# A change to a kernel

A Trainium2 kernel in raw Bass. Each change is traced through the code before it is run; then its result is given, and at the end why.

## The inputs

From the reference program:

~~~python
D_MODEL = 1024
BATCH = 1
SEQ = 256
DEPTH = 1
RW_HEAD_DIM = 64
RW_WIDTH = D_MODEL // 2
RW_HEADS = RW_WIDTH // RW_HEAD_DIM
RW_DECAY_RANK = 64
RW_ICLR_RANK = 64
RW_GATE_RANK = 128
RW_GN_EPS = 64e-5
RET_QK_DIM = 64
RET_QK_WIDTH = D_MODEL // 2
RET_HEADS = RET_QK_WIDTH // RET_QK_DIM
RET_V_DIM = 2 * RET_QK_DIM
RET_V_WIDTH = RET_HEADS * RET_V_DIM
RET_CHUNK = 128
ROPE_BASE = 10000.0
RET_GN_EPS = 1e-5
D_FF = 2816
CONV_WIDTH = 3
RMS_EPS = 1e-6
RW_SIZES = (RW_WIDTH, RW_WIDTH, RW_WIDTH, RW_DECAY_RANK, RW_ICLR_RANK, RW_GATE_RANK)
RET_SIZES = (RET_QK_WIDTH, RET_QK_WIDTH, RET_V_WIDTH, RET_V_WIDTH)
RW_COLS = sum(RW_SIZES)
RET_COLS = sum(RET_SIZES)
IN_SIZES = (RW_COLS, RET_COLS, D_MODEL, D_MODEL)
IN_COLS = sum(IN_SIZES)
DEPTH_2 = 2
N_A_LAYERS = DEPTH_2 // 2
N_B_LAYERS = DEPTH_2 - N_A_LAYERS
SSM_EXPAND = 2
D_INNER = SSM_EXPAND * D_MODEL
SSM_HEAD_DIM = 64
SSM_HEADS = D_INNER // SSM_HEAD_DIM
SSM_GROUPS = 4
SSM_HPG = SSM_HEADS // SSM_GROUPS
def setup_inputs(seed=0):
    out = dict(first_inputs(seed))
    for name, value in second_inputs(seed + 1).items():
        if name != "x":
            out[name + "_2"] = value
    return out
def setup_inputs(seed=0):
    import zlib
    import numpy as np
    out = dict(_drawn_inputs(seed))
    spreads = {}
    factors = {'rw_w2': 8.0,
     'rw_lnx_b': 8.0,
     'ffn_conv_b': 6.115,
     'ssm_conv_b_2': 3.968,
     'kv_norm_w_2': 8.0,
     'k_norm_w_2': 8.0,
     'attn_norm_w_2': 8.0,
     'q_norm_w_2': 8.0,
     'attn_sinks_2': 34.393,
     'ple_norm_w_2': 8.0}
    for name, (base, spread) in spreads.items():
        noise = np.random.default_rng([zlib.crc32(name.encode()), seed]).standard_normal(out[name].shape)
        drawn = base * np.exp(spread * noise) if base else spread * noise
        out[name] = jnp.asarray(drawn.astype(out[name].dtype))
    for name, factor in factors.items():
        out[name] = (out[name] * factor).astype(out[name].dtype)
    return out
~~~

## The kernel

This version passes the check below. Parts that the changes do not touch are left out, as marked.

~~~python
from contextlib import ExitStack
import numpy as np
import concourse.bass as bass
from concourse import mybir
F32 = mybir.dt.float32
F32R = mybir.dt.float32r
I32 = mybir.dt.int32
ALU = mybir.AluOpType
ACT = mybir.ActivationFunctionType
AX = mybir.AxisListType
P = 128
D = 1024
KT = D // P
T = 256
NEG = -1.0e30
# ... lines 16 to 32 left out
    before = np.where(col > row, 0.0, NEG)
# ... lines 34 to 45 left out
RW = (6, 2, 3, 0, 1, 4, 5)
def weight_units():
    out = []
    def turned(name, w, c0, cols, first=0):
        for j in range(first, cols // 256):
            out.append((f"{name}{j}", w, 0, KT, c0 + 256 * j, 256))
    def rows(name, w, c0):
        for half in range(2):
            out.append((f"{name}.{half}", w, 4 * half * P, 4, c0, 512))
# ... lines 55 to 115 left out
def build(nc, io, out, where, ncols):
    ctx = ExitStack()
    with ctx:
# ... lines 119 to 121 left out
        def sem(name):
            if name not in sems:
                sems[name] = ctx.enter_context(nc.semaphore(name))
            return sems[name]
# ... lines 126 to 130 left out
        cols = sb("cols", [P, 512])
# ... lines 132 to 134 left out
        postw = sb("postw", [P, D])
        rowp = sb("rowp", [P, 64 + 64 + 16 + 32 * 3])
        h = sb("h", [P, 2, D])
        xT = (sb("xT_upper", [P, KT, T], F32R), sb("xT_lower", [P, KT, T], F32R))
# ... lines 139 to 141 left out
        arena = sb("arena", [P, ARENA])
# ... lines 143 to 158 left out
        def sm(at, *shape):
            n = int(np.prod(shape))
            v = small[:, at:at + n]
            if len(shape) == 2:
                v = v.rearrange("p (a b) -> p a b", a=shape[0])
            if len(shape) == 3:
                v = v.rearrange("p (a b c) -> p a b c", a=shape[0], b=shape[1])
            return v
        def two(at, at2, *shape):
            return ar(at, *shape, of=split_arena), ar(at2, *shape, of=split_arena)
        hs = ar(0, 2, D)
        tmph = hs
# ... lines 171 to 186 left out
        yrwT = two(15376, 12304, 4, T)
        vr, gr = h, ar(2048, 2, D)
        sg = ar(21520, 2, 2, D)
# ... lines 190 to 192 left out
        orow = ar(13328, 2, D)
# ... lines 194 to 200 stand in the diff
        xbc = ar(6144, 24, T)
        cbm = postw[:, :].rearrange("p (a b) -> p a b", a=2)
# ... lines 203 to 213 left out
        xT2 = two(20480, 22528, KT, T)
# ... lines 215 to 223 left out
        ao = ar(21504, 2, D)
        aoT = two(9216, 11264, KT, T)
        ssq, rstd = sm(0, 4), sm(4, 4)
# ... lines 227 to 230 left out
        nacs = sm(136, 2, 32)
        ang, cosd, sind = sm(520, 4, 32), sm(648, 4, 64), sm(904, 4, 64)
# ... lines 233 to 238 stand in the diff
        keep = sm(1308, 14)
# ... lines 240 to 246 left out
        colat, at = {}, 0
# ... lines 248 to 252 left out
        def pc(name, j, r0=0):
            a = colat[(name, r0)] + j
            return cols[:, a:a + 1]
        def pcs(name, n, r0=0):
# ... lines 257 to 284 left out
        def take(pe, key, bank):
            if uses[bank]:
                pe.wait_ge(psum_emptied[bank], uses[bank])
            uses[bank] += 1
            use_of[key] = (bank, uses[bank])
            return PS[bank]
        def fill(ins, key):
            ins.then_inc(psum_full[use_of[key][0]], 1)
        def full(eng, key):
            bank, n = use_of[key]
            eng.wait_ge(psum_full[bank], n)
            return PS[bank]
        def empty(ins, key):
            ins.then_inc(psum_emptied[use_of[key][0]], 1)
        def emptied(eng, *keys):
            for key in keys:
                bank, n = use_of[key]
                eng.wait_ge(psum_emptied[bank], n)
# ... lines 303 to 309 stand in the diff
        block = ctx.enter_context(nc.Block())
        @block.tensor
        def _(pe):
            mm = pe.matmul
            def turns(key, bank, ins):
                ps = take(pe, key, bank)
                for j, a in enumerate(ins):
# ... lines 317 to 324 stand in the diff
                                                               for j in range(4)])
            def mm3(out, a, b, start, stop):
                mm(out, a[0], b[0], start=start, stop=False)
                mm(out, a[0], b[1], start=False, stop=False)
                return mm(out, a[1], b[0], start=False, stop=stop)
            def unit(name):
                n = index[name]
                pe.wait_ge(lowers, n + 1)
                return tiles(part(upper, PARTS, n), n), tiles(part(lower, LOADS, n), n)
            def both(x, *at):
                return x[0][at], x[1][at]
            def used(name, last=None, key=None):
                if key is None:
                    used_count[0] += 1
                    last.then_inc(units_used, 1)
                    unit_done[index[name]] = (units_used, used_count[0])
                else:
                    unit_done[index[name]] = (psum_full[use_of[key][0]], use_of[key][1])
            every = slice(None)
            def turned(name, keys, banks, norm=None):
                w = unit(name)
                for c in range(2):
# ... lines 347 to 374 stand in the diff
                    if ready:
                        ready(2 * half + i + 1)
# ... lines 377 to 381 left out
                used(f"{name}.{half}", *((last,) if half == 0 else (None, keys[1])))
            def rows(name, keys, banks, x, ready=None):
# ... lines 384 to 389 stand in the diff
                pe.wait_ge(sem(f"stage_landed{g}"), 16 * len(STAGES[g]))
# ... lines 391 to 596 left out
            def o_turns(i):
                pe.wait_ge(sem("o_rows"), i + 1)
                for q in range(2):
                    turns(("oT", i, q), 4 + 2 * i + q,
# ... lines 601 to 615 stand in the diff
                    b = 4 * ((j + 1) % 2) + 2 * v
# ... lines 617 to 623 stand in the diff
                for i in range(2):
# ... lines 625 to 679 left out
            def carried(g):
                emptied(pe, ("sst", g))
                ps = take(pe, ("yo", g), 6)
                fill(mm(ps[:, :], xbc[:, 20 + g, P:2 * P], ss0[:, g, :], start=True, stop=True), ("yo", g))
            def group_turns(g, i):
# ... lines 685 to 708 stand in the diff
            turns(("bR",), 5, [xbc[:, 16 + g, 0:P] for g in range(4)])
# ... lines 710 to 732 left out
            for z, (g, n, hf) in enumerate(STEPS):
# ... lines 734 to 745 left out
                if z % 4 == 2:
# ... lines 747 to 764 stand in the diff
                    for i in range(2):
                        ps = take(pe, ("pp", m, f, i), 4 + 2 * f + i)
                        for k in range(2):
                            last = mm3(ps[:, :], both(pT, every, k, slice(i * P, i * P + P)),
# ... lines 769 to 785 stand in the diff
                rows_half(f"ain{j}", half, ps[j], [("ain", j, i) for i in range(2)], xT)
# ... lines 787 to 832 left out
            for z in range(len(UNITS)):
# ... lines 834 to 841 left out
# ... lines 842 to 850 stand in the diff
            xr = io["x"].rearrange("o (i p) d -> p (o i) d", p=P)
            for i in range(2):
                sp.dma_start(h[:, i, :], xr[:, i, :]).then_inc(sem(f"x_landed{i}"), 16)
                if i == 0:
                    sp.dma_start(ident, io["table"][:, 0:P]).then_inc(sem("ident_landed"), 16)
            for n, (name, w, r0, nk, c0, width) in enumerate(units):
                if n == 2:
                    sp.dma_start(consts[:, P:ncols], io["table"][:, P:ncols]).then_inc(sem("consts_landed"), 16)
                w, _, layer = w.partition(":")
                src = io[w][int(layer or 0)] if len(io[w].shape) == 3 else io[w]
                if n >= LOADS:
                    sp.wait_ge(*unit_done[n - LOADS])
# ... lines 863 to 871 stand in the diff
                at = 0
                for name, r0, n in parts:
# ... lines 874 to 882 left out
                    pool.dma_start(stage[at:at + n, g, :], src[r0:r0 + n, :]).then_inc(sem(f"stage_landed{g}"), 16)
# ... lines 884 to 911 left out
            pool.wait_ge(sem("h_ready"), 2)
            spread_row(postw[:, :], io["norm_ffn_post"][0], "postw_landed")
            for m in range(2):
                pool.wait_ge(sem("h_ready" if m else "yz_ready"), 8)
# ... lines 916 to 918 left out
        def _(act):
            chain = [0]
            def link(ins):
                chain[0] += 1
                ins.then_inc(sem("act_chain"), 1)
                act.wait_ge(sem("act_chain"), chain[0])
            A = act.activation
            split_at = [0]
            def split_to(name, more=0):
                while split_at[0] <= min(index[name] + more + PARTS - 2, len(units) - 1):
                    n = split_at[0]
                    act.wait_ge(unit_landed[n % LOADS], 16 * (n // LOADS + 1))
                    part_free(act, n)
                    A(part(upper, PARTS, n), part(loaded, LOADS, n), ACT.Copy).then_inc(uppers, 1)
                    split_at[0] += 1
            def upper_of(dst, key, k0, i, n=4):
# ... lines 935 to 968 stand in the diff
            act.wait_ge(sem("eps_set"), 1)
# ... lines 970 to 975 left out
            def dense(place):
                before, after = quarters[place]
# ... lines 978 to 1078 left out
            def norm_root(count, i, m):
                act.wait_ge(sem("gn_var"), count)
                A(rs8[:, i:m, 0:8], var[:, i:m, 0:8], ACT.Sqrt).then_inc(sem("gn_root"), 1)
# ... lines 1082 to 1087 left out
            A(yrwT[0][:, :, :], yrw[:, :, :], ACT.Copy).then_inc(sem("yrwT_upper"), 1)
# ... lines 1089 to 1094 left out
                    split_to(f"{name}.{r // 4 - 1}", 2)
# ... lines 1096 to 1110 stand in the diff
                    A(actT[0][:, 2 * j + c, :], acc[:, j % 2, c, :], ACT.Copy).then_inc(sem("actT_upper"), 1)
            for j in range(11):
# ... lines 1113 to 1123 left out
                for c in range(2):
# ... lines 1125 to 1135 stand in the diff
            def x_rows(q):
                for i in range(2):
                    copy(xs[:, i, 512 * q:512 * q + 512], ("xsT", i, q))
            for c in range(24):
# ... lines 1140 to 1144 left out
                A(cacc[:, c % 4, :], ps[:, 0:T], ACT.Identity, bias=scb(c), scale=scw(3, c)).then_inc(sem("stap0"), 1)
# ... lines 1146 to 1217 left out
            def embedding_upper(m):
# ... lines 1219 to 1242 stand in the diff
                empty(A(dst, ps[:, :], ACT.Copy), key)
            def head_root(count, m):
                act.wait_ge(sem("hn_in"), count)
                A(rs8[:, :, 0:m], var[:, :, 0:m], ACT.Sqrt).then_inc(sem("hn_root"), 1)
# ... lines 1247 to 1273 left out
            for z in range(len(UNITS)):
# ... lines 1275 to 1293 left out
                if z == 10:
# ... lines 1295 to 1302 stand in the diff
            chain = [0]
            def link(ins):
                chain[0] += 1
                ins.then_inc(sem("ve_chain"), 1)
                ve.wait_ge(sem("ve_chain"), chain[0])
            TT, TS, STT = ve.tensor_tensor, ve.tensor_scalar, ve.scalar_tensor_tensor
            mul, add, sub, mx_ = ALU.mult, ALU.add, ALU.subtract, ALU.max
            def bc(a, *shape):
                return a.broadcast_to(list(shape))
            def four(ps, a=4):
                return ps[:, :].rearrange("p (a b) -> p a b", a=a)
            split_at, xl, lowered = [0], [0], [0]
            def split_to(name, more=0):
                while split_at[0] <= min(index[name] + more + PARTS - 2, len(units) - 1):
                    n = split_at[0]
                    ve.wait_ge(uppers, n + 1)
                    TT(part(lower, LOADS, n), part(loaded, LOADS, n), part(upper, PARTS, n).bitcast(F32), sub) \
                        .then_inc(lowers, 1)
                    split_at[0] += 1
            def lower_of(dst, key, k0, i, n=4):
                lowered[0] += 1
                ve.wait_ge(sem("operand_uppers"), lowered[0])
                ps = full(ve, key)
                c = (slice(None), slice(k0, k0 + n), slice(P * i, P * i + P))
                empty(TT(dst[1][c], four(ps, n), dst[0][c].bitcast(F32), sub), key)
            link(ve.memset(eps6, 1e-6))
            ve.nop().then_inc(sem("eps_set"), 1)
            def columns(g):
                m = sum(p[2] for p in STAGES[g])
# ... lines 1332 to 1389 stand in the diff
            link(TS(om[:, :], pcs("rw_k_a", 4), -1.0, 1.0, mul, add))
            ve.nop().then_inc(sem("keep_ready"), 1)
# ... lines 1392 to 1394 left out
            def dense(place):
                before, after = quarters[place]
# ... lines 1397 to 1652 left out
            TT(yrwT[1][:, :, :], yrw[:, :, :], yrwT[0][:, :, :].bitcast(F32), sub).then_inc(sem("yrwT_ready"), 1)
# ... lines 1654 to 1660 left out
                    emptied(ve, (f"rs{f}", i))
# ... lines 1662 to 1689 stand in the diff
                    TT(actT[1][:, 2 * j + c, :], acc[:, j % 2, c, :], actT[0][:, 2 * j + c, :].bitcast(F32), sub) \
                        .then_inc(sem("act_ready"), 1)
            for j in range(11):
# ... lines 1693 to 1708 left out
                for c in range(2):
                    ve.wait_ge(sem("gelu"), 2 * j + c + 1)
# ... lines 1711 to 1720 stand in the diff
            ve.nop().then_inc(sem("masks_ready"), 1)
# ... lines 1722 to 1730 left out
            def step_logs():
# ... lines 1732 to 1734 left out
                TT(adt[:, :, :], dtv[:, :, :], bc(arow.unsqueeze(1), P, 2, 32), mul).then_inc(sem("adt_ready"), 1)
# ... lines 1736 to 1852 left out
            def embedding_lower(m):
                lowered[0] += 1
                ve.wait_ge(sem("operand_uppers"), lowered[0])
# ... lines 1856 to 1877 stand in the diff
                        emptied(ve, ("pg", m, f, i))
# ... lines 1879 to 1881 left out
                        ve.nop().then_inc(sem("ple_used"), 1)
                        TT(h[:, i, c], h[:, i, c], tmph[:, i, c], add).then_inc(sem("out_ready") if m else sem("ple_joined"), 1)
# ... lines 1884 to 1893 stand in the diff
                    link(ve.tensor_reduce(var[:, i, 0:n], sq[:, i, :, :], AX.X, add))
                TS(var[:, :, 0:n], var[:, :, 0:n], scale / 64, scale * 1e-6, mul, add).then_inc(sem("hn_in"), 1)
            def norm_apply(x, n, w, count):
                ve.wait_ge(sem("hn_root"), count)
# ... lines 1898 to 1965 left out
            for z in range(len(UNITS)):
# ... lines 1967 to 1977 left out
                if z == 10:
# ... lines 1979 to 1987 stand in the diff
# ... lines 1988 to 1999 left out
~~~

## The check

Each version is built for the chip and then run in the instruction-level simulator with its race detector on. The run must end, and the outputs must be finite and agree with the reference within bounds. A version can fail by a data race, a semaphore race, a deadlock, NaN or inf, wrong values, a read of memory that it has not written, or a refusal by the build. The simulator fills memory that was never written with NaN and refuses most reads of bytes that still belong to an earlier tile. The race detector takes semaphore waits and drains, with what follows from them, as order. Queue order serves between TensorE's matmuls and transposes, except in the row-tile case below; on another engine it does not order a compute instruction's write after an earlier compute instruction's read, whatever the distance. It also counts as data races, when nothing orders them, two engines on one PSUM bank and 32-partition quadrant, reads included; two matmuls from different row tiles of one tiling mode into one bank and quadrant; and two Pool instructions in which different Q7 cores both read or both write the same 16 partitions, the cores being counted from each operand's start partition. A wait on an engine's compute instruction covers its earlier compute instructions. Most reads of SBUF or PSUM bytes last written under another tensor's name are refused, padding included.

## Change 1, to the kernel above

~~~diff
--- before.py
+++ after.py
@@ -194,7 +194,8 @@
         oT = two(17424, 4096, KT, T)
         ro = lora
         mrow, mT = ar(13328, 2, D), two(9232, 11280, KT, T)
-        mtmp = ar(19472, 512)
+        mtmp = ar(19472, 2, 512)
+        squares = ar(13312, 2, 512)
         actT = two(2048, 7680, 22, T)
         acc = ar(13312, 2, 4, T)
         zrow = ar(2048, 2, 2048)
@@ -233,6 +234,7 @@
         angn = sm(1160, 4, 32)
         posf = sm(1288, 4)
         fcol = sm(1292, 4)
+        halfsq = sm(72, 2)
         om = sm(1296, 4)
         den, dsk = sm(1308, 12, 4), sm(1356, 2, 4)
         eps6 = sm(1364, 1)
@@ -303,7 +305,6 @@
         NORMS = ["norm_mix_pre", "norm_ffn_pre", "ssm_norm_w_2", "ple_norm_w_2", "attn_norm_w_2", "ple_norm_w_2"]
         quarters = quarters_before()
         K_DECAY = -float(np.exp(-0.5))
-        norm_keys = lambda n: [("nT", n, i, q) for i in range(2) for q in range(2)]
         STEPS = [(g, n, hf) for g in range(4) for n in range(2) for hf in range(2)]
         UNITS = [(n, u, o, gh) for u in range(2) for n in range(2) for o in range(2) for gh in range(n + 1)]
         HEADS = [4 if n == 0 else 2 for n, _, _, _ in UNITS]
@@ -317,8 +318,8 @@
                     m, n = a.shape
                     last = pe.transpose(ps[0:n, j * P:j * P + m], a, ident[0:m, 0:m])
                 fill(last, key)
-            def norm_turns(n):
-                for i in range(2):
+            def norm_turns(n, tiles=(0, 1)):
+                for i in tiles:
                     pe.wait_ge(sem("rows_scaled"), 2 * n + i + 1)
                     for q in range(2):
                         turns(("nT", n, i, q), (0 if n in (1, 3, 5) else 4) + 2 * i + q, [hs[:, i, P * (4 * q + j):P * (4 * q + j + 1)]
@@ -347,28 +348,32 @@
                     ps = take(pe, keys[c], banks[c])
                     for k in range(KT):
                         if norm is not None and c == 0 and k % 4 == 0:
-                            xT_ready(norm, 2 + k // 2)
+                            xT_ready(norm, 3 + k // 4)
                         last = mm3(ps[:, 0:T], both(w, every, k, slice(c * P, c * P + P)), both(xT, every, k, every),
                                    k == 0, k == KT - 1)
                     fill(last, keys[c])
                 used(name, key=keys[1])
-            def deep_product(name, n, xt, key, banks, before={}):
-                ps = {(i, f): take(pe, (key, i, f), banks + 2 * i + f) for i in range(2) for f in range(2)}
-                for t in range(n):
-                    if t in before:
-                        before[t]()
-                    if t % 2 == 0:
-                        w = unit(f"{name}{t // 2}")
-                    for i in range(2):
-                        for f in range(2):
-                            last = mm3(ps[i, f][:, :], both(xt, every, t, slice(i * P, i * P + P)),
-                                       both(w, every, t % 2, slice(512 * f, 512 * f + 512)), t == 0, t == n - 1)
-                            if t == n - 1:
-                                fill(last, (key, i, f))
-                    if t == n - 1:
-                        used(f"{name}{t // 2}", key=(key, 1, 1))
-                    elif t % 2:
-                        used(f"{name}{t // 2}", last)
+            def deep_product(name, n, xt, key, banks, before={}, lead=0, tail=0):
+                order = ([(t, i) for i in range(2) for t in range(lead)] +
+                         [(t, i) for t in range(lead, n - tail) for i in range(2)] +
+                         [(t, i) for i in range(2) for t in range(n - tail, n)])
+                ps, ws, left = {}, {}, [4] * (n // 2)
+                for t, i in order:
+                    if (t, i) in before:
+                        before[t, i]()
+                    u = t // 2
+                    if u not in ws:
+                        ws[u] = unit(f"{name}{u}")
+                    for f in range(2):
+                        if t == 0:
+                            ps[i, f] = take(pe, (key, i, f), banks + 2 * i + f)
+                        last = mm3(ps[i, f][:, :], both(xt, every, t, slice(i * P, i * P + P)),
+                                   both(ws[u], every, t % 2, slice(512 * f, 512 * f + 512)), t == 0, t == n - 1)
+                        if t == n - 1:
+                            fill(last, (key, i, f))
+                    left[u] -= 1
+                    if left[u] == 0:
+                        used(f"{name}{u}", *((last,) if u < n // 2 - 1 else (None, (key, 1, 1))))
             def rows_half(name, half, ps, keys, x, ready=None):
                 w = unit(f"{name}.{half}")
                 for i in range(2):
@@ -384,6 +389,23 @@
                 ps = [take(pe, keys[i], banks[i]) for i in range(2)]
                 for half in range(2):
                     rows_half(name, half, ps, keys, x, ready)
+            def rows_by_tile(name, keys, banks, x, ready, between=None):
+                ws = [unit(f"{name}.0"), None]
+                for i in range(2):
+                    ps = take(pe, keys[i], banks[i])
+                    for half in range(2):
+                        if between and half and i == 0:
+                            between()
+                        if ws[half] is None:
+                            ws[half] = unit(f"{name}.{half}")
+                        ready(2 * i + half + 1)
+                        for k in range(4):
+                            last = mm3(ps[:, :], both(x, every, 4 * half + k, slice(i * P, i * P + P)),
+                                       both(ws[half], every, k, every), half + k == 0, half == 1 and k == 3)
+                        if half:
+                            fill(last, keys[i])
+                        if i:
+                            used(f"{name}.{half}", *((last,) if half == 0 else (None, keys[1])))
             def xT_ready(n, pieces):
                 pe.wait_ge(sem("xT_lower_ready"), 4 * n + pieces)
             def column_turns(g):
@@ -601,15 +623,21 @@
                           [orow[:, i, P * (4 * q + j):P * (4 * q + j) + P] for j in range(4)])
             pe.wait_ge(sem("yrwT_ready"), 1)
             o_turns(0)
-            deep_product("brw", 4, yrwT, "brw", 0, {3: lambda: o_turns(1)})
-            emptied(pe, *[("oT", i, q) for i in range(2) for q in range(2)])
-            deep_product("bret", 8, oT, "bret", 4)
-            pe.wait_ge(sem("merged"), 1)
-            for i in range(2):
+            deep_product("brw", 4, yrwT, "brw", 0, {(3, 0): lambda: o_turns(1)})
+            def m_turns(i):
+                pe.wait_ge(sem("merged"), i + 1)
                 for q in range(2):
                     turns(("mT", i, q), 2 * i + q, [mrow[:, i, P * (4 * q + j):P * (4 * q + j) + P] for j in range(4)])
-            emptied(pe, *[("mT", i, q) for i in range(2) for q in range(2)])
-            deep_product("wo", 8, mT, "wo", 4)
+            def turned_half(x, i, q):
+                return lambda: emptied(pe, (x, i, q))
+            deep_product("bret", 8, oT, "bret", 4,
+                         {(0, 0): turned_half("oT", 0, 0), (0, 1): turned_half("oT", 1, 0),
+                          (3, 0): turned_half("oT", 0, 1), (3, 1): turned_half("oT", 1, 1),
+                          (7, 1): lambda: m_turns(0)}, tail=4)
+            deep_product("wo", 8, mT, "wo", 4,
+                         {(0, 0): turned_half("mT", 0, 0), (4, 0): turned_half("mT", 0, 1),
+                          (2, 0): lambda: m_turns(1),
+                          (0, 1): turned_half("mT", 1, 0), (4, 1): turned_half("mT", 1, 1)}, lead=4, tail=4)
             norm_turns(1)
             for j in range(11):
                 for v, name in enumerate("gv"):
@@ -617,7 +645,7 @@
                     turned(f"up{j}{name}", [("up", j, 2 * v), ("up", j, 2 * v + 1)], (b, b + 1),
                            1 if j == v == 0 else None)
             act_tiles = lambda t: lambda: pe.wait_ge(sem("act_ready"), t + 2)
-            deep_product("dn", 22, actT, "dn", 0, {t: act_tiles(t) for t in range(0, 22, 2)})
+            deep_product("dn", 22, actT, "dn", 0, {(t, 0): act_tiles(t) for t in range(0, 22, 2)}, tail=4)
             norm_turns(2)
             def x_turns(q):
                 pe.wait_ge(sem("xbc_ready"), 4 * q + 4)
@@ -685,24 +713,25 @@
                 pe.wait_ge(sem("yg_rows"), 2 * g + i + 1)
                 turns(("gT", g, i), 7, [xs[:, i, 512 * g + P * j:512 * g + P * j + P] for j in range(4)])
             out_banks = {}
-            def out_tile(t):
+            def out_tile(t, tiles=(0, 1)):
                 g = t // 4
                 if t == 0:
                     for i in range(2):
                         for f in range(2):
                             out_banks[i, f] = take(pe, ("so", i, f), 2 * i + f)
                 w = unit(f"so{t // 2}")
-                for i in range(2):
+                for i in tiles:
                     pe.wait_ge(sem("ygT_ready"), 2 * g + i + 1)
                     for f in range(2):
                         last = mm3(out_banks[i, f][:, :], both(ygT[g % 2], every, t % 4, slice(i * P, i * P + P)),
                                    both(w, every, t % 2, slice(512 * f, 512 * f + 512)), t == 0, t == 15)
                         if t == 15:
                             fill(last, ("so", i, f))
-                if t == 15:
-                    used("so7", key=("so", 1, 1))
-                elif t % 2:
-                    used(f"so{t // 2}", last)
+                if 1 in tiles:
+                    if t == 15:
+                        used("so7", key=("so", 1, 1))
+                    elif t % 2:
+                        used(f"so{t // 2}", last)
             z_piece(0, 0, 0)
             z_piece(0, 0, 1)
             pe.wait_ge(sem("xbc_ready"), 24)
@@ -747,18 +776,20 @@
                     carried(g)
             for t in range(8, 12):
                 out_tile(t)
-            for i in range(2):
-                group_turns(3, i)
-            out_tile(12)
+            group_turns(3, 0)
             def embedding_turns(m):
                 pe.wait_ge(sem("p_landed"), 16 * (m + 1))
                 turns(("pT", m), 7, [prow[:, i, P * k:P * k + P] for k in range(2) for i in range(2)])
-            out_tile(13)
-            embedding_turns(0)
-            out_tile(14)
-            out_tile(15)
+            for i in range(2):
+                for t in range(12, 16):
+                    if i and t == 13:
+                        embedding_turns(0)
+                    out_tile(t, (i,))
+                    if i == 0 and t == 12:
+                        group_turns(3, 1)
             def embed(m):
                 n = 3 if m == 0 else 5
+                norm_turns(n, (0,))
                 emptied(pe, ("pT", m))
                 w = unit(f"pp{m}")
                 for f in range(2):
@@ -769,17 +800,17 @@
                                        both(w, every, k, slice(512 * f, 512 * f + 512)), k == 0, k == 1)
                         fill(last, ("pp", m, f, i))
                 used(f"pp{m}", key=("pp", m, 1, 1))
-                norm_turns(n)
+                norm_turns(n, (1,))
                 for f in range(2):
-                    rows(f"pg{m}{f}", [("pg", m, f, i) for i in range(2)], (2 * f, 2 * f + 1), xT,
-                         None if f else lambda pieces: xT_ready(n, pieces))
+                    rows_by_tile(f"pg{m}{f}", [("pg", m, f, i) for i in range(2)], (2 * f, 2 * f + 1), xT,
+                                 lambda pieces: xT_ready(n, pieces))
             embed(0)
-            norm_turns(4)
-            rows("kv", [("kv", i) for i in range(2)], (0, 1), xT2, lambda pieces: pe.wait_ge(sem("xT2_lower_ready"), pieces))
+            norm_turns(4, (0,))
+            rows_by_tile("kv", [("kv", i) for i in range(2)], (0, 1), xT2,
+                         lambda pieces: pe.wait_ge(sem("xT2_lower_ready"), pieces), lambda: norm_turns(4, (1,)))
             AIN = ((2, 3), (0, 1), (2, 3), (2, 3))
-            for j in range(2):
-                rows(f"ain{j}", [("ain", j, i) for i in range(2)], AIN[j], xT,
-                     None if j else lambda pieces: xT_ready(4, pieces))
+            rows_by_tile("ain0", [("ain", 0, i) for i in range(2)], AIN[0], xT, lambda pieces: xT_ready(4, pieces))
+            rows("ain1", [("ain", 1, i) for i in range(2)], AIN[1], xT)
             def ain_half(j, half, ps={}):
                 if half == 0:
                     ps[j] = [take(pe, ("ain", j, i), AIN[j][i]) for i in range(2)]
@@ -842,9 +873,9 @@
                 if z in OUT_TURNS:
                     out_turns(*OUT_TURNS[z])
             out_turns(1, 1, 12, 4)
-            deep_product("ao", 8, aoT, "fo", 0, {0: lambda: emptied(pe, ("aoT", 0, 0), ("aoT", 1, 0)),
-                                                 4: lambda: emptied(pe, ("aoT", 0, 1), ("aoT", 1, 1)),
-                                                 5: lambda: embedding_turns(1)})
+            deep_product("ao", 8, aoT, "fo", 0, {(0, 0): lambda: emptied(pe, ("aoT", 0, 0), ("aoT", 1, 0)),
+                                                 (4, 0): turned_half("aoT", 0, 1), (4, 1): turned_half("aoT", 1, 1),
+                                                 (5, 1): lambda: embedding_turns(1)}, tail=4)
             embed(1)
         @block.sync
         def _(sp):
@@ -863,9 +894,12 @@
                 sp.dma_start(tiles(part(loaded, LOADS, n), n),
                              src[r0:r0 + nk * P, c0:c0 + width].rearrange("(k p) c -> p k c", p=P)) \
                     .then_inc(unit_landed[n % LOADS], 16)
-            sp.wait_ge(sem("out_ready"), 4)
-            sp.dma_start(out.rearrange("o (i p) d -> p (o i) d", p=P), h[:, :, :]).then_inc(sem("out_written"), 16)
-            sp.wait_ge(sem("out_written"), 16)
+            out_rows = out.rearrange("o (i p) d -> p (o i) d", p=P)
+            for z in range(4):
+                c = slice(512 * (z // 2), 512 * (z // 2) + 512)
+                sp.wait_ge(sem("out_ready"), z + 1)
+                sp.dma_start(out_rows[:, z % 2, c], h[:, z % 2, c]).then_inc(sem("out_written"), 16)
+            sp.wait_ge(sem("out_written"), 64)
         @block.gpsimd
         def _(pool):
             for g, parts in enumerate(STAGES):
@@ -935,34 +969,47 @@
                 ps = full(act, key)
                 A(dst[0][:, k0:k0 + n, P * i:P * i + P], ps[:, :].rearrange("p (a b) -> p a b", a=n), ACT.Copy) \
                     .then_inc(sem("operand_uppers"), 1)
-            def norm_upper(n):
-                for x in ((xT2, xT) if n == 4 else (xT,)):
+            def norm_upper(n, x=xT, tiles=(0, 1)):
+                for i in tiles:
                     for q in range(2):
-                        for i in range(2):
-                            xs_count[0] += 1
-                            act.wait_ge(sem("xT_scaled"), xs_count[0])
-                            A(x[0][:, 4 * q:4 * q + 4, P * i:P * i + P],
-                              hs[:, i, 512 * q:512 * q + 512].rearrange("p (a b) -> p a b", a=4), ACT.Copy) \
-                                .then_inc(sem("xT_upper_ready"), 1)
+                        xs_count[0] += 1
+                        act.wait_ge(sem("xT_scaled"), xs_count[0])
+                        A(x[0][:, 4 * q:4 * q + 4, P * i:P * i + P],
+                          hs[:, i, 512 * q:512 * q + 512].rearrange("p (a b) -> p a b", a=4), ACT.Copy) \
+                            .then_inc(sem("xT_upper_ready"), 1)
+            def root_table():
+                A(sm(76, 1), eps6, ACT.Sqrt)
             xs_count = [0]
+            def row_sums(n, i):
+                if n == 0:
+                    act.wait_ge(sem(f"x_landed{i}"), 16)
+                else:
+                    act.wait_ge(sem("h_ready"), 2 * n + i - 1)
+                A(hs[:, i, :], h[:, i, :], ACT.Square, accum_out=ssq[:, i:i + 1]).then_inc(sem("sq_done"), 1)
+                act.wait_ge(sem("sq_done"), 2 * n + i + 1)
+                act.wait_ge(sem("eps_set"), 1)
+                A(rstd[:, i:i + 1], ssq[:, i:i + 1], ACT.Sqrt, scale=1.0 / D, bias=eps6).then_inc(sem("root"), 1)
             def norm(n):
                 for i in range(2):
-                    if n == 0:
-                        act.wait_ge(sem(f"x_landed{i}"), 16)
-                    else:
-                        act.wait_ge(sem("h_ready"), 2 * n + i - 1)
-                    A(hs[:, i, :], h[:, i, :], ACT.Square, accum_out=ssq[:, i:i + 1]).then_inc(sem("sq_done"), 1)
-                    act.wait_ge(sem("sq_done"), 2 * n + i + 1)
-                    act.wait_ge(sem("eps_set"), 1)
-                    A(rstd[:, i:i + 1], ssq[:, i:i + 1], ACT.Sqrt, scale=1.0 / D, bias=eps6).then_inc(sem("root"), 1)
-            def post_norm(key, count):
+                    row_sums(n, i)
+            def post_sums(key, n, i):
+                z = 2 * i
+                ps = full(act, (key, i, 0))
+                A(squares[:, 0, :], ps[:, :], ACT.Square, accum_out=ssq[:, z:z + 1]).then_inc(sem("post_sq"), 1)
+                act.wait_ge(sem("post_sq"), 4 * (n - 1) + z + 1)
+                A(halfsq[:, i:i + 1], ssq[:, z:z + 1], ACT.Identity, scale=1.0 / D, bias=eps6).then_inc(sem("post_half"), 1)
+                act.wait_ge(sem("post_weighed"), 4 * (n - 1) + z + 1)
+                ps = full(act, (key, i, 1))
+                A(squares[:, 1, :], ps[:, :], ACT.Square, accum_out=ssq[:, z + 1:z + 2]).then_inc(sem("post_sq"), 1)
+                act.wait_ge(sem("post_half"), 2 * (n - 1) + i + 1)
+                act.wait_ge(sem("post_sq"), 4 * (n - 1) + z + 2)
+                A(rstd[:, 2 + i:3 + i], ssq[:, z + 1:z + 2], ACT.Sqrt, scale=1.0 / D, bias=halfsq[:, i:i + 1]) \
+                    .then_inc(sem("root2"), 1)
+            def post_norm(key, m, n):
+                root_table()
                 for i in range(2):
-                    for f in range(2):
-                        ps = full(act, (key, i, f))
-                        A(hs[:, i, 512 * f:512 * f + 512], ps[:, :], ACT.Square,
-                          accum_out=ssq[:, 2 * i + f:2 * i + f + 1]).then_inc(sem("post_sq"), 1)
-                act.wait_ge(sem("post_sum"), count)
-                A(rstd[:, 0:2], ssq[:, 0:2], ACT.Sqrt, scale=1.0 / D, bias=eps6).then_inc(sem("root2"), 1)
+                    post_sums(key, m, i)
+                    row_sums(n, i)
             def copy(dst, key, w=512, func=ACT.Copy):
                 ps = full(act, key)
                 empty(A(dst, ps[:, 0:w], func), key)
@@ -1096,15 +1143,16 @@
             for i in range(2):
                 for q in range(2):
                     upper_of(oT, ("oT", i, q), 4 * q, i)
-            split_to("bret3", 2)
+            split_to("bret3")
             for i in range(2):
                 for q in range(2):
                     upper_of(mT, ("mT", i, q), 4 * q, i)
-            split_to("wo3", 1)
-            post_norm("wo", 1)
+                if i == 0:
+                    split_to("wo0")
+            split_to("wo3")
+            post_norm("wo", 1, 1)
+            norm_upper(1)
             split_to("wo3", 2)
-            norm(1)
-            norm_upper(1)
             def act_upper(j):
                 for c in range(2):
                     act.wait_ge(sem("act_product"), 2 * j + c + 1)
@@ -1125,11 +1173,10 @@
                     emptied(act, ("up", j, c))
                     A(acc[:, j % 2, c, :], acc[:, j % 2, c, :], ACT.Gelu_apprx_tanh).then_inc(sem("gelu"), 1)
             act_upper(10)
-            split_to("dn10", 1)
-            post_norm("dn", 2)
+            split_to("dn10")
+            post_norm("dn", 2, 2)
+            norm_upper(2)
             split_to("dn10", 2)
-            norm(2)
-            norm_upper(2)
             def z_gate(j):
                 for i in range(2):
                     copy(zrow[:, i, 512 * j:512 * j + 512], ("z", j, i), func=ACT.Silu)
@@ -1219,24 +1266,40 @@
                 ps = full(act, ("pT", m))
                 A(pT[0][:, :, :], ps[:, :].rearrange("p (a b) -> p a b", a=2), ACT.Copy).then_inc(sem("operand_uppers"), 1)
             split_to("so6")
+            split_to("so7")
             embedding_upper(0)
-            split_to("so7", 2)
             def embed(m):
                 n = 3 if m == 0 else 5
-                norm(n)
-                norm_upper(n)
+                before = "so7" if m == 0 else "ao3"
+                root_table()
+                row_sums(n, 0)
+                split_to(before, 1)
+                row_sums(n, 1)
+                norm_upper(n, xT, (0,))
+                split_to(before, 2)
+                norm_upper(n, xT, (1,))
                 for f in range(2):
-                    split_to(f"pg{m}{f}.1", 2 - f)
+                    if f == 0:
+                        split_to(f"pg{m}0.1")
                     for i in range(2):
                         z = 2 * f + i
                         ps = full(act, ("pg", m, f, i))
                         if z >= 2 or m:
                             act.wait_ge(sem("ple_used"), 4 * m + z - 1)
                         empty(A(psg[:, z % 2, :], ps[:, :], ACT.Sigmoid), ("pg", m, f, i))
+                        if f == 0:
+                            split_to(f"pg{m}0.1", 1 + i)
+                        elif m == 0 and i == 0:
+                            root_table()
+                            row_sums(4, 0)
             embed(0)
-            split_to("kv.1")
-            norm(4)
-            norm_upper(4)
+            root_table()
+            split_to("pg01.1", 1)
+            norm_upper(4, xT2, (0,))
+            row_sums(4, 1)
+            norm_upper(4, xT2, (1,))
+            split_to("pg01.1", 2)
+            norm_upper(4, xT)
             def head_rows(dst, sq, key, cols_):
                 ps = full(act, key)
                 A(sq, ps[:, 0:cols_], ACT.Square).then_inc(sem("hn_sq"), 1)
@@ -1295,8 +1358,8 @@
                     upper_of(aoT, ("aoT", 0, 1), 4, 0)
             upper_of(aoT, ("aoT", 1, 1), 4, 1)
             split_to("ao2")
+            split_to("ao3")
             embedding_upper(1)
-            split_to("ao3", 2)
             embed(1)
         @block.vector
         def _(ve):
@@ -1332,58 +1395,58 @@
                 ps = full(ve, ("cols", g))
                 empty(ve.tensor_copy(cols[:, STAGE_AT[g]:STAGE_AT[g] + m], ps[:, 0:m]), ("cols", g))
                 emptied(ve, ("cols", g))
-            def norm(n, name, r0=0):
-                for i in range(2):
-                    ve.wait_ge(sem("root"), 2 * n + i + 1)
-                    link(ve.reciprocal(rstd[:, i:i + 1], rstd[:, i:i + 1]))
-                    TS(hs[:, i, :], h[:, i, :], rstd[:, i:i + 1], None, mul).then_inc(sem("rows_scaled"), 1)
-                if n == 0:
-                    columns(0)
-                for x, w in (((xT2, "kv_norm_w_2"), (xT, name)) if n == 4 else ((xT, name),)):
-                    def scale(p):
-                        q, i = divmod(p, 2)
-                        ps = full(ve, ("nT", n, i, q))
-                        g = cols[:, colat[(w, r0)] + 4 * q:colat[(w, r0)] + 4 * q + 4]
-                        if x is xT and n == 4:
-                            ve.wait_ge(sem("xT2_lower_ready"), p + 1)
-                        TT(four(hs[:, i, 512 * q:512 * q + 512]), four(ps), bc(g.unsqueeze(2), P, 4, P), mul) \
-                            .then_inc(sem("xT_scaled"), 1)
-                    def lower_piece(p):
-                        q, i = divmod(p, 2)
-                        xl[0] += 1
-                        ve.wait_ge(sem("xT_upper_ready"), xl[0])
-                        c = (slice(None), slice(4 * q, 4 * q + 4), slice(P * i, P * i + P))
-                        TT(x[1][c], four(hs[:, i, 512 * q:512 * q + 512]), x[0][c].bitcast(F32), sub) \
-                            .then_inc(sem("xT2_lower_ready" if x is xT2 else "xT_lower_ready"), 1)
-                    scale(0)
-                    scale(1)
-                    if n == 0:
-                        split_to(f"rw{RW[0]}", -1)
-                    for p in range(4):
-                        lower_piece(p)
-                        if p < 2:
-                            scale(p + 2)
-                for i in range(2):
+            def row_scale(n, i):
+                ve.wait_ge(sem("root"), 2 * n + i + 1)
+                link(ve.reciprocal(rstd[:, i:i + 1], rstd[:, i:i + 1]))
+                TS(hs[:, i, :], h[:, i, :], rstd[:, i:i + 1], None, mul).then_inc(sem("rows_scaled"), 1)
+            def scale(n, i, x, w, r0=0):
+                for q in range(2):
+                    ps = full(ve, ("nT", n, i, q))
+                    g = cols[:, colat[(w, r0)] + 4 * q:colat[(w, r0)] + 4 * q + 4]
+                    if x is xT and n == 4:
+                        ve.wait_ge(sem("xT2_lower_ready"), 2 * i + q + 1)
+                    TT(four(hs[:, i, 512 * q:512 * q + 512]), four(ps), bc(g.unsqueeze(2), P, 4, P), mul)                         .then_inc(sem("xT_scaled"), 1)
+            def lower_rows(n, i, x):
+                for q in range(2):
+                    xl[0] += 1
+                    ve.wait_ge(sem("xT_upper_ready"), xl[0])
+                    c = (slice(None), slice(4 * q, 4 * q + 4), slice(P * i, P * i + P))
+                    TT(x[1][c], four(hs[:, i, 512 * q:512 * q + 512]), x[0][c].bitcast(F32), sub)                         .then_inc(sem("xT2_lower_ready" if x is xT2 else "xT_lower_ready"), 1)
+                if x is xT:
                     for q in range(2):
                         empty(ve.nop(), ("nT", n, i, q))
-            def post_norm(key, n):
-                ve.wait_ge(sem("post_sq"), 4 * n)
-                v = ssq[:, :].rearrange("p (a b) -> p a b", a=2)
-                link(TT(rstd[:, 2:4], v[:, :, 0], v[:, :, 1], add))
-                ve.tensor_copy(ssq[:, 0:2], rstd[:, 2:4]).then_inc(sem("post_sum"), 1)
-                ve.wait_ge(sem("root2"), n)
-                link(ve.reciprocal(rstd[:, 0:2], rstd[:, 0:2]))
-                ve.wait_ge(sem("postw_landed"), 16 * n)
+            def post_rows(key, m, i):
+                ve.wait_ge(sem("postw_landed"), 16 * m)
                 ve.wait_ge(sem("x_again"), 16)
-                for i in range(2):
-                    for f in range(2):
-                        c = slice(512 * f, 512 * f + 512)
-                        ps = full(ve, (key, i, f))
-                        empty(STT(out=tmph[:, i, c], in0=ps[:, :], scalar=rstd[:, i:i + 1], in1=postw[:, c],
-                                  op0=mul, op1=mul), (key, i, f))
-                    emptied(ve, (key, i, 0), (key, i, 1))
-                    TT(h[:, i, :], h[:, i, :], tmph[:, i, :], add).then_inc(sem("h_ready"), 1)
-            norm(0, "norm_mix_pre")
+                for f in (1, 0):
+                    if f == 0:
+                        ve.wait_ge(sem("post_sq"), 4 * (m - 1) + 2 * i + 1)
+                    c = slice(512 * f, 512 * f + 512)
+                    ps = full(ve, (key, i, f))
+                    TT(tmph[:, i, c], ps[:, :], postw[:, c], mul).then_inc(sem("post_weighed"), 1)
+                ve.wait_ge(sem("root2"), 2 * (m - 1) + i + 1)
+                link(ve.reciprocal(rstd[:, 2 + i:3 + i], rstd[:, 2 + i:3 + i]))
+                ve.wait_ge(sem("post_weighed"), 4 * (m - 1) + 2 * i + 2)
+                STT(out=h[:, i, :], in0=tmph[:, i, :], scalar=rstd[:, 2 + i:3 + i], in1=h[:, i, :], op0=mul, op1=add)                     .then_inc(sem("h_ready"), 1)
+                for f in range(2):
+                    empty(ve.nop(), (key, i, f))
+            def post_norm(key, m, n, w):
+                post_rows(key, m, 0)
+                row_scale(n, 0)
+                post_rows(key, m, 1)
+                scale(n, 0, xT, w)
+                row_scale(n, 1)
+                lower_rows(n, 0, xT)
+                scale(n, 1, xT, w)
+                lower_rows(n, 1, xT)
+            for i in range(2):
+                row_scale(0, i)
+            columns(0)
+            scale(0, 0, xT, "norm_mix_pre")
+            split_to(f"rw{RW[0]}", -1)
+            lower_rows(0, 0, xT)
+            scale(0, 1, xT, "norm_mix_pre")
+            lower_rows(0, 1, xT)
             split_to(f"rw{RW[1]}")
             columns(1)
             link(TS(keep[:, :], pcs("rw_mu", 14), -1.0, 1.0, mul, add))
@@ -1662,28 +1725,32 @@
             for i in range(2):
                 for q in range(2):
                     lower_of(oT, ("oT", i, q), 4 * q, i)
-            split_to("bret3", 2)
+            split_to("bret0")
             for i in range(2):
                 for f in range(2):
                     c = slice(512 * f, 512 * f + 512)
                     ps = full(ve, ("brw", i, f))
                     empty(TT(mrow[:, i, c], ps[:, :], sg[:, i, 0, c], mul), ("brw", i, f))
             emptied(ve, *[("brw", i, f) for i in range(2) for f in range(2)])
-            for i in range(2):
+            split_to("bret3")
+            def merge(i):
                 for f in range(2):
                     c = slice(512 * f, 512 * f + 512)
                     ps = full(ve, ("bret", i, f))
-                    empty(TT(mtmp, ps[:, :], sg[:, i, 1, c], mul), ("bret", i, f))
-                    emptied(ve, ("bret", i, f))
-                    link(TT(mrow[:, i, c], mrow[:, i, c], mtmp, add))
-            ve.nop().then_inc(sem("merged"), 1)
-            for i in range(2):
-                for q in range(2):
-                    lower_of(mT, ("mT", i, q), 4 * q, i)
-            split_to("wo3", 1)
-            post_norm("wo", 1)
+                    empty(TT(mtmp[:, f, :], ps[:, :], sg[:, i, 1, c], mul), ("bret", i, f))
+                emptied(ve, ("bret", i, 0), ("bret", i, 1))
+                TT(mrow[:, i, :], mrow[:, i, :], mtmp.rearrange("p a b -> p (a b)"), add).then_inc(sem("merged"), 1)
+            merge(0)
+            for q in range(2):
+                lower_of(mT, ("mT", 0, q), 4 * q, 0)
+            ve.wait_ge(sem("merged"), 1)
+            merge(1)
+            split_to("wo0")
+            for q in range(2):
+                lower_of(mT, ("mT", 1, q), 4 * q, 1)
+            split_to("wo3")
+            post_norm("wo", 1, 1, "norm_ffn_pre")
             split_to("wo3", 2)
-            norm(1, "norm_ffn_pre")
             def act_lower(j):
                 for c in range(2):
                     ve.wait_ge(sem("actT_upper"), 2 * j + c + 1)
@@ -1711,10 +1778,9 @@
                     emptied(ve, ("up", j, c + 2))
                     TT(acc[:, b, c, :], acc[:, b, c, :], acc[:, b, 2 + c, :], mul).then_inc(sem("act_product"), 1)
             act_lower(10)
-            split_to("dn10", 1)
-            post_norm("dn", 2)
+            split_to("dn10")
+            post_norm("dn", 2, 2, "ssm_norm_w_2")
             split_to("dn10", 2)
-            norm(2, "ssm_norm_w_2")
             ve.tensor_copy(masks[:, 0, :], ident).then_inc(sem("mask_parts"), 1)
             TS(masks[:, 1, :], const("incl"), 1.0, 2.0 ** 100, sub, mul).then_inc(sem("mask_parts"), 1)
             ve.wait_ge(sem("mask_parts"), 2)
@@ -1856,22 +1922,31 @@
                 ps = full(ve, ("pT", m))
                 empty(TT(pT[1][:, :, :], four(ps, 2), pT[0][:, :, :].bitcast(F32), sub), ("pT", m))
             split_to("so6")
-            embedding_lower(0)
-            split_to("so7", 1)
-            def plain_join(key):
-                for i in range(2):
-                    for f in range(2):
-                        c = slice(512 * f, 512 * f + 512)
-                        ps = full(ve, (key, i, f))
-                        empty(TT(h[:, i, c], h[:, i, c], ps[:, :], add), (key, i, f))
-                    emptied(ve, (key, i, 0), (key, i, 1))
-                    ve.nop().then_inc(sem("h_ready"), 1)
+            split_to("so7")
+            def plain_join(key, i):
+                for f in range(2):
+                    c = slice(512 * f, 512 * f + 512)
+                    ps = full(ve, (key, i, f))
+                    empty(TT(h[:, i, c], h[:, i, c], ps[:, :], add), (key, i, f))
+                emptied(ve, (key, i, 0), (key, i, 1))
+                ve.nop().then_inc(sem("h_ready"), 1)
             def embed(m):
                 n = 3 if m == 0 else 5
-                split_to(f"pg{m}0.0")
-                norm(n, "ple_norm_w_2", 8 * m)
+                key, before = ("so", "so7") if m == 0 else ("fo", "ao3")
+                w = ("ple_norm_w_2", 8 * m)
+                plain_join(key, 0)
+                embedding_lower(m)
+                row_scale(n, 0)
+                plain_join(key, 1)
+                scale(n, 0, xT, *w)
+                row_scale(n, 1)
+                lower_rows(n, 0, xT)
+                split_to(before, 2)
+                scale(n, 1, xT, *w)
+                lower_rows(n, 1, xT)
                 for f in range(2):
-                    split_to(f"pg{m}{f}.1", 2 - f)
+                    if f == 0:
+                        split_to(f"pg{m}0.1")
                     for i in range(2):
                         z = 2 * f + i
                         c = slice(512 * f, 512 * f + 512)
@@ -1884,10 +1959,21 @@
                         if m == 0 and f:
                             ve.wait_ge(sem("ple_joined"), z + 1)
                             ve.nop().then_inc(sem("h_ready"), 1)
-            plain_join("so")
+                        if f == 0:
+                            split_to(f"pg{m}0.1", 1 + i)
+                        elif m == 0 and i == 0:
+                            row_scale(4, 0)
             embed(0)
-            split_to("kv.1")
-            norm(4, "attn_norm_w_2")
+            scale(4, 0, xT2, "kv_norm_w_2")
+            lower_rows(4, 0, xT2)
+            split_to("pg01.1", 1)
+            row_scale(4, 1)
+            scale(4, 1, xT2, "kv_norm_w_2")
+            lower_rows(4, 1, xT2)
+            split_to("pg01.1", 2)
+            for i in range(2):
+                scale(4, i, xT, "attn_norm_w_2")
+                lower_rows(4, i, xT)
             def norm_sums(n, sq, count, scale):
                 ve.wait_ge(sem("hn_sq"), 2 * count)
                 for i in range(2):
@@ -1979,9 +2065,7 @@
                     lower_of(aoT, ("aoT", 0, 1), 4, 0)
             lower_of(aoT, ("aoT", 1, 1), 4, 1)
             split_to("ao2")
-            embedding_lower(1)
-            split_to("ao3", 1)
-            plain_join("fo")
+            split_to("ao3")
             embed(1)
 def kernel(**inputs):
     import concourse.bacc as bacc
~~~

### Trace

1. Hunks in order.
- Layout: `mtmp` grows to `ar(19472, 2, 512)`. New `squares = ar(13312, 2, 512)` and `halfsq = sm(72, 2)`. `norm_keys` goes.
- PE: `norm_turns` takes tiles. `turned` waits for `3 + k // 4` pieces. `deep_product` gets a (t, i) order with `lead` and `tail`. `rows_by_tile` is new. `o_turns`, `m_turns`, `bret`, `wo` and `dn` are re-ordered over banks 0-7.
- PE second layer: `out_tile` by tile; `embed`, `kv` and `ain0` by tile; `ao` with tail 4.
- SP: four output DMAs, `out_written` to 64.
- ACT: `norm_upper`, `row_sums`, `post_sums` (semaphores `post_sq`, `post_half`, `post_weighed`, `root2`), `root_table`, new `split_to` places.
- DVE: `row_scale`, `scale`, `lower_rows`, `post_rows`, `merge`, `plain_join` per tile.

2. `mtmp`: 1024 words from 19472 end at 20496. `sg` starts at 21520 and `oT` upper (17424 + 2048) ends at 19472. `merge` fills both halves, waits `emptied` on both `bret` banks, then adds, and `ve.wait_ge(sem("merged"), 1)` precedes the second fill. Closed by those waits.

3. `squares`: 1024 words, 13312 to 14336. Neighbours live around it:
- `actT = two(2048, 7680, 22, T)`: 5632 words each, so the lower part ends at 13312. Abuts, no overlap.
- `mrow = ar(13328, 2, D)`: 13328 to 15376.
- `mT = two(9232, 11280, KT, T)`: 2048 words each, upper 9232-11280, lower 11280-13328.

So the last 16 words of `mT[1]`, 13312-13327, lie inside `squares[:, 0, :]` (13312-13823). Is `split_arena`, from which `two` cuts, the same memory as `arena`? Its definition is left out, but printed offsets interlock: `yrwT` lower ends at 13328 where `orow` starts, `orow` ends at 15376 where `yrwT` upper starts, `mT` lower ends at 13328 where `mrow` starts, and `actT` lower ends at 13312 where `acc` starts. The two views share one offset space. Open: is `mT[1]` still live when `squares` is written?

4. Which part of `mT[1]` is it? Word 13312 - 11280 = 2032 = 7·256 + 240. That is k = 7, tokens 240-255, so row tile i = 1. It is read by `both(xt, every, t, slice(i * P, i * P + P))` at t = 7, i = 1 (words 13200-13327), through `mm(out, a[1], b[0], ...)` in `mm3`.

5. Order of `wo`, n = 8, lead = 4, tail = 4: (0..3, i=0), (0..3, i=1), an empty middle, (4..7, i=0), (4..7, i=1). At (7, 0), f = 0, `fill(last, (key, i, f))` signals ("wo", 0, 0). Still to come on PE are (7, 0) f = 1 and all of (4..7, 1), sixteen further f-groups less none for tile 1's last half: 4 steps × 2 f = 8 groups of `mm3`. The last two groups read the words in question. (The count is 8; the "sixteen" is struck.)

6. ACT meanwhile: `split_to("wo3")`, then `post_norm("wo", 1, 1)`, `root_table()`, `post_sums("wo", 1, 0)`: `ps = full(act, (key, i, 0))` followed by `A(squares[:, 0, :], ps[:, :], ACT.Square, ...)`. The only wait between is bank 4's `psum_full`. Could an earlier ACT wait cover (7, 1)? `split_to("wo3")` may wait on units done through `part_free`; the unit holding t = 7 is wo3 itself, whose completion is ("wo", 1, 1), recorded by `used`, and splitting wo3 for this read cannot wait for that read. Units beyond wo3 reached by `index + PARTS - 2` reuse slots of earlier units; were one to need wo3 done, the slot would be PARTS units later, beyond that bound. So no wait covers it.

7. Could PE be ordered the other way, before the write? The `before` hooks on `wo` are `emptied` of `mT` and `m_turns(1)`; none follows the `squares` write. The read is thus unordered with the write, and on time the write comes about when PE starts tile 1's tail, before its k = 7 step. In the earlier order both row tiles finished at t = 7 together, and squares went to `hs`, so the overlap is new. The Trainium skill's architecture page states that engines run in parallel and order only through semaphores. This is a data race on SBUF.

8. Rest of `squares` against `mrow`: `mrow[:, 0]` spans 13328-14351. Its transposes `m_turns(0)` and `m_turns(1)` were completed before ACT's `upper_of(mT, ...)` passed `full`. Closed. For `dn`, `actT` ends at 13312 and `acc` is dead by then: every `act_lower` precedes the final product. Closed.

9. Does anything fail earlier? `turned` with the i-major pieces: k = 0 needs i1,q0, the third piece; `3 + 0` = 3, and k = 4 gives 4. Closed. `bret`: order (0..3 by i alternately), (4..7, 0), (4..7, 1); `m_turns(0)` at (7, 1) waits `merged` 1, which needs only ("bret", 0, 0/1), filled at (7, 0). Closed. Key lookup: `turned_half("mT", 1, 0)` runs at (0, 1), after `m_turns(1)` at (2, 0) has set the key. Closed.

10. Deadlock in `wo`: DVE does `merge(1)`, then `split_to("wo0")`, then lowers mT tile 1. PE at (0, 0) needs wo0, and `bret` is already over, so `merge(1)` runs. At (2, 0) `m_turns(1)` comes before `unit("wo1")`, so DVE's lowering and `split_to("wo3")` can proceed. wo0 is released at (1, 1), before wo2 is needed at (4, 0). Closed.

11. Post norm handshake, i = 0: DVE weighs f = 1 (`post_weighed` 1) while ACT squares f = 0 (`post_sq` 1). Each then crosses: ACT waits `post_weighed` 1, DVE waits `post_sq` 1, so no bank is shared. `halfsq` is awaited by `post_half` before use as bias. `row_sums` writes `hs` after `h_ready`, which follows the STT reading `tmph`. Closed. Whether `sm(72, 2)` and `sm(76, 1)` are free depends on left-out lines.

12. Later: SP takes z = 0..3 as (i, f) = (0,0), (1,0), (0,1), (1,1), DVE's f-outer order; 4·16 = 64. `out_tile` by tile releases units only when `1 in tiles`. These hold in the printed lines, and come after `wo` anyway.

13. Weighing: the overlap of `squares` with the tail of `mT` lower is met at the first post norm, on every schedule unordered. The same event could also spoil values or be refused as a read under another name, but the unordered pair of ACT write and PE read is the direct fault. Forecast: a data race reported between ACT's square of ("wo", 0, 0) and PE's t = 7, i = 1 matmuls.

Verdict before the run: it fails with a data race (chance of passing: 4 in 100).

### Result

The version failed with a data race.

~~~text
RaceCondition: Single-core race (core 0)
READ(split_arena_51) without proper synchronization with prior op WRITE(arena) which is Activation instruction #167, but this READ is only synchronized with Activation instructions through #164.
Prior Instruction I-6788 : ACT Activation wait:S[psum_full4]>=29 out=[dt.float32@arena_set+13312:[[26128, 128], [1, 512]], dt.float32@small_set:[[1408, 128], [1, 1]]] in=[dt.float32@bank4_set:[[512, 128], [1, 512]], 0, 1, 0] func=ActivationFunctionType.Square  update:S[post_sq]++1
Current Instruction I-2108 :  PE Matmult out=[dt.float32@bank6_set:[[512, 128], [1, 512]]] in=[dt.float32r@upper_set+1024:[[6144, 128], [1, 512]], dt.float32r@split_arena_51_set+13200:[[26128, 128], [1, 128]]] start_tensor_calc=False stop_tensor_calc=True tile_size=(128, 128) tile_position=(0, 0)  update:S[psum_full6]++1
~~~

## Trying a fix

Steps 3 to 7 found this fault. WRITE(arena) at 13312 is the `squares[:, 0, :]` square, bank4 count 29; READ(split_arena_51) at 13200 is t = 7, i = 1 into bank6, running to 13327. The overlap is 16 words. The base of `squares` must clear `mT[1]`.

~~~diff
--- before.py
+++ after.py
@@ -196,5 +196,5 @@
         mrow, mT = ar(13328, 2, D), two(9232, 11280, KT, T)
         mtmp = ar(19472, 2, 512)
-        squares = ar(13312, 2, 512)
+        squares = ar(13328, 2, 512)
         actT = two(2048, 7680, 22, T)
         acc = ar(13312, 2, 4, T)
~~~

`squares` now spans 13328 to 14351, exactly `mrow[:, 0]`, whose transposes precede the `mT` uppers on ACT. At `dn` it also covers 16 words of `acc[:, 1, 0, :]`; `act_ready` reaching 22 before the fill of ("dn", 0, 0) orders their last uses. The early square of row tile 0 stays. The remaining risks are a left-out tensor starting at 14336 and a later fault that this race hid, in the second layer's new order. Chance of passing: 77 in 100.

The patched version passed the check.

The pass confirms that 13328 clears the last word of `mT[1]`. The patch cures the fault: no order is added, and the early square of row tile 0 and the row-tile order stay; it gives nothing up. The run showed neither remaining risk of the forecast, the left-out tensor at 14336 or a hidden later fault; the patched version was not run on a chip. No other printed place shows the same slip.

## Why change 1 failed

Scratch that one compute engine writes may take words of an operand that another reads only once semaphore waits or drains, with what follows from them, cover the last reads of those words. The fill of one row tile's bank covers the matmuls before it and none of the other tile's that follow. This is the rule of semaphore order between engines that step 7 takes from the Trainium skill. Before the change the squares went to `hs`, which shares no word with `mT`. A chip is exposed too: late matmuls can take squares as operand values (not run).

The trace in hindsight. Steps 3 to 7 reached the real cause.

Step 1 is loose in listing `o_turns` as re-ordered: `o_turns(0)` still precedes "brw" and `o_turns(1)` still runs just before its t = 3; what moved is the waits on the "oT" banks.

Step 5 is false in "sixteen further f-groups". Tile 1's tail has 4 · 2 = 8, and (7, 0) f = 1 makes 9; the step itself struck sixteen and gave 8 for the tail.

Step 8 is false in "Its transposes `m_turns(0)` and `m_turns(1)`", said of `mrow[:, 0]`: only `m_turns(0)` reads that row; `m_turns(1)` reads `mrow[:, 1]`.

Step 3 inferred that `arena` and `split_arena` share storage; the message, pairing the two names, settles it. Step 6 guessed at the left-out `part_free` and `PARTS`; the message's missing synchronization settles that no such wait covers the read. Step 11's small-buffer doubt raised no failure in the patched version.

To carry over. When a product is re-ordered so that one row tile finishes early, and scratch moves into an operand's arena, compare the scratch's whole range of words with the operand's. Where they share words, check that a wait before the scratch's first write covers the last reads of those words, the other row tile's included.
